# A change to a kernel

A Trainium2 kernel in Tile. Each change is traced through the code before it is run; then its result is given, and at the end why.

## The inputs

From the reference program:

~~~python
D_MODEL = 1024
BATCH = 1
SEQ = 256
DEPTH = 1
MEM_LEN = 256
DA_HEADS = 8
DA_DK = D_MODEL // (2 * DA_HEADS)
DA_DV = 2 * DA_DK
Q_BLOCK = 128
RET_HEADS = 4
RET_DV = D_MODEL // RET_HEADS
RET_DK = RET_DV // 2
RET_CHUNK = 128
MEM_HEADS = 4
MEM_DH = D_MODEL // MEM_HEADS
N_BRANCH = 3
BRANCH_W = D_MODEL
N_GROUPS = 4
EXPERTS_PER_GROUP = 4
N_EXPERTS = N_GROUPS * EXPERTS_PER_GROUP
EXPERT_TOPK = 2
D_FF_EXPERT = D_MODEL // 2
DEEPNORM_ALPHA = (2.0 * DEPTH) ** 0.25
DEEPNORM_BETA = (8.0 * DEPTH) ** -0.25
EPS = 1e-5
SPLIT_SIZES = (DA_HEADS * 2 * DA_DK, DA_HEADS * 2 * DA_DK, DA_HEADS * DA_DV,
               RET_HEADS * RET_DK, RET_HEADS * RET_DK, RET_HEADS * RET_DV, RET_HEADS * RET_DV,
               MEM_HEADS * MEM_DH, N_BRANCH * D_MODEL)
SPLIT_POINTS = tuple(int(v) for v in np.cumsum(SPLIT_SIZES)[:-1])
IN_WIDTH = int(sum(SPLIT_SIZES))
VALUE_SLOTS = (2, 5)
kernel_name = 'hybrid_diffattn_retention_memxattn_hmoe_deepnorm'
~~~

The reference program's inputs, by name, type and shape:

~~~text
x: float32 [1, 256, 1024]
mem: float32 [1, 256, 1024]
w_in: float32 [1, 1024, 10240]
b_gate: float32 [1, 3072]
w_mem_kv: float32 [1, 1024, 2048]
da_lambda: float32 [1, 4, 64]
da_norm_g: float32 [1, 128]
ret_gn_g: float32 [1, 1024]
ret_gn_b: float32 [1, 1024]
w_branch: float32 [1, 3, 1024, 1024]
w_o: float32 [1, 1024, 1024]
ln1_g: float32 [1, 1024]
ln1_b: float32 [1, 1024]
w_rg: float32 [1, 1024, 4]
b_rg: float32 [1, 4]
w_re: float32 [1, 1024, 16]
b_re: float32 [1, 16]
w1: float32 [1, 16, 1024, 512]
w3: float32 [1, 16, 1024, 512]
w2: float32 [1, 16, 512, 1024]
ln2_g: float32 [1, 1024]
ln2_b: float32 [1, 1024]
~~~

## The kernel

This version passes the check below. Parts that the changes do not touch are left out, as marked.

~~~python
import math
from contextlib import ExitStack
import concourse.bass as bass
import concourse.tile as tile
from concourse import mybir
from concourse._compat import with_exitstack
from concourse.masks import make_identity
F32 = mybir.dt.float32
F32R = mybir.dt.float32r
BF16 = mybir.dt.bfloat16
I32 = mybir.dt.int32
AF = mybir.ActivationFunctionType
OP = mybir.AluOpType
AX = mybir.AxisListType
PSUM = bass.MemoryType.PSUM
T, D = 256, 1024
KC = D // 128
NT = T // 128
ALPHA = 2.0 ** 0.25
EPS = 1e-5
LAM0 = 0.2
DA_H, RET_H, MEM_H = 8, 4, 4
NE = 16
FF = 512
SLOTS = 64
BIG = 1e30
RAW_BUFS = 7
HL_BUFS = 4
AHEAD = (5,) * 16
RW = (3, 4, 5)
G0 = (4, 6, 5, 7)
LO = 1
GATHER = (10, 13, 17, 21, 25, 28, 32, 34)
BACK = (37, 40, 45, 50)
BACK0 = (48, 50, 52, 56)
PROD = 8
WARM = (8, 8, 28)
FALLBACK = True
class Weights:
    def __init__(self, nc, pools, halves, plain=(), pieces={}):
        self.nc = nc
        self.raw_p, self.hl_p, self.region = pools
        self.halves = halves
        self.plain = set(plain)
        self.pieces = pieces
        self.n = 2 * len(halves)
        self.raw, self.hl, self.where = {}, {}, {}
        self.loaded = 0
        self.ready = 0
        self.copied = 0
        self.reach = self.n
        self.done = 0
        self.lent = set()
    def load(self, where=None, parts=1):
        if self.loaded == len(self.halves) or (where is not None and where not in self.lent):
            return
        i = self.loaded
        parts = self.pieces.get(i, parts)
        if where is None:
            t = self.raw_p.tile([128, 4, 512], F32, name="raw")
        else:
            t = self.region(where, [128, 4, 512], name="lraw")
        for v, src in self.halves[i]:
            d = v(t)
            n = src.shape[1]
            s = max(1, n // parts)
            for k in range(0, n, s):
                self.nc.sync.dma_start(d[:, k:k + s], src[:, k:k + s])
        self.raw[i], self.where[i] = t, where
        self.loaded += 1
    def lend(self, where):
        self.lent.add(where)
        self.load(where)
    def take_back(self, where):
        self.lent.discard(where)
    def free(self, i):
        del self.raw[i]
        self.load(self.where[i])
    def view(self, j):
        return self.raw[j // 2][:, 2 * (j % 2):2 * (j % 2) + 2, :]
    def copy(self, limit):
        while self.copied < min(self.n, self.done + self.reach) and len(self.hl) < limit and self.copied // 2 in self.raw:
            j = self.copied
            self.copied += 1
            if j // 2 in self.plain:
                continue
            hi = self.hl_p.tile([128, 2, 512], F32R, name="hi")
            lo = self.hl_p.tile([128, 2, 512], F32R, name="lo")
            self.nc.scalar.copy(hi, self.view(j))
            self.hl[j] = (hi, lo)
    def rest(self, count, eng=None):
        while self.ready < self.copied and count > 0:
            j = self.ready
            self.ready += 1
            if j // 2 in self.plain:
                continue
            count -= 1
            hi, lo = self.hl[j]
            (eng or self.nc.vector).tensor_sub(lo, self.view(j), hi)
            if j % 2 == 1:
                self.free(j // 2)
    def fill(self, limit):
        self.rest(self.n)
        while True:
            c = self.copied
            self.copy(min(limit, len(self.hl) + 1))
            self.rest(self.n)
            if self.copied == c:
                return
    def parts(self, j):
        return (self.view(j),) if j // 2 in self.plain else self.hl[j]
    def used(self, j):
        self.done = j + 1
        if j // 2 in self.plain:
            if j % 2 == 1:
                self.free(j // 2)
        else:
            del self.hl[j]
def half_views(w):
    v = w.rearrange("(k p) n -> p k n", p=128)
    n = v.shape[1]
    return [[(lambda t: t, v[:, i:i + 4, :])] for i in range(0, n, 4)]
def down_halves(w2):
    v = w2.rearrange("(k p) n -> p k n", p=128)
    return [[(lambda t: t.rearrange("p (k m) n -> p k (m n)", m=2), v[:, i:i + 2, :])] for i in range(0, 4, 2)]
# ... lines 126 to 145 left out
):
    nc = tc.nc
    ctx.enter_context(tc.manual_schedule())
    consts = ctx.enter_context(tc.tile_pool(name="consts", bufs=1))
    reg = ctx.enter_context(tc.tile_pool(name="reg", bufs=1))
    raw_p = ctx.enter_context(tc.tile_pool(name="rawp", bufs=RAW_BUFS))
    hl_p = ctx.enter_context(tc.tile_pool(name="hlp", bufs=HL_BUFS))
    work = ctx.enter_context(tc.tile_pool(name="work", bufs=2))
    tags = {"mp": ("wA", 3), "daz": ("wA", 3), "sig": ("wB", 3), "mpT": ("wB", 3), "daT": ("wC", 2), "dao": ("wC", 2),
            "daa": ("wD", 2)}
    def temp(shape, name, dt=F32):
        tag, bufs = tags[name]
        return work.tile(shape, dt, name=name, tag=tag, bufs=bufs)
    small = ctx.enter_context(tc.tile_pool(name="small", bufs=2))
    psum = ctx.enter_context(tc.tile_pool(name="psum", bufs=4, space=PSUM))
    def region(i, shape, dt=F32, name="r"):
        return reg.tile(shape, dt, name=f"{name}_{i}", tag=f"R{i}")
    def bank(tag, shape, bufs=4):
        t = psum.tile([128, 512], F32, name=tag, tag=tag, bufs=bufs)
        if shape is None:
            return t
        a, b = shape
        return t.rearrange("p (a b) -> p a b", a=a)
# ... lines 169 to 172 left out
    def block(w, c0):
        return half_views(w[:, c0:c0 + 512])
    def add(kind, g, src, c0):
        names.append((kind, g))
        halves.extend(block(src, c0))
# ... lines 178 to 199 left out
    halves += [wo_l[0], wo_r[0], wo_l[1], wo_r[1]]
    ups = [block(w1[0, e], 0) + block(w3[0, e], 0) for e in range(NE)]
    downs = [down_halves(w2[0, e]) for e in range(NE)]
    plain = []
    halves += ups[0]
    for e in range(NE):
        if e + 1 < NE:
            halves += ups[e + 1]
        plain += [len(halves) + h for h in range(2)]
        halves += downs[e]
    W = Weights(nc, (raw_p, hl_p, region), halves, plain, {len(halves) - 1: 2})
    cols_t = consts.tile([128, 24 + 8 + 8 + 1 + 16], F32, name="cols_t")
    mraw = raw_p.tile([128, KC, T], F32, name="raw")
    mv_ = memT.rearrange("(k p) t -> p k t", p=128)
    nc.sync.dma_start(mraw[:, 0:2], mv_[:, 0:2])
    W.load(parts=2)
    for k in range(2, KC, 2):
        nc.sync.dma_start(mraw[:, k:k + 2], mv_[:, k:k + 2])
    W.load(parts=2)
    xraw = raw_p.tile([128, KC, T], F32, name="raw")
    nc.sync.dma_start(xraw, xT.rearrange("(k p) t -> p k t", p=128))
    for _ in range(RAW_BUFS - 4):
        W.load()
    nc.scalar.dma_start(cols_t, cols)
    lam_t = temp([128, 4, 64], "daz")
    nc.scalar.dma_start(lam_t, bass.AP(tensor=da_lambda.tensor, offset=da_lambda.offset, ap=[[0, 128], [1, 256]]))
    br_t = consts.tile([128, 20], F32, name="br_t")
    nc.scalar.dma_start(br_t, bass.AP(tensor=b_r.tensor, offset=b_r.offset, ap=[[0, 128], [1, 20]]))
    def split_to(hi, lo, src, step):
        n = src.shape[1]
        for k in range(0, n, step):
            nc.scalar.copy(hi[:, k:k + step], src[:, k:k + step])
            nc.vector.tensor_sub(lo[:, k:k + step], src[:, k:k + step], hi[:, k:k + step])
    junk = consts.tile([128, 128], F32, name="junk")
    nc.gpsimd.memset(junk, 1.0)
    nc.scalar.activation(junk[:, 0:1], junk[:, 0:1], AF.Exp)
    mh = region(2, [128, KC, T], F32R, "mh")
    ml = region(3, [128, KC, T], F32R, "ml")
    split_to(mh[:, 0:2], ml[:, 0:2], mraw[:, 0:2], 2)
    W.fill(1)
    split_to(mh[:, 2:4], ml[:, 2:4], mraw[:, 2:4], 2)
    W.fill(2)
    split_to(mh[:, 4:8], ml[:, 4:8], mraw[:, 4:8], 2)
    W.fill(4)
    xh = region(0, [128, KC, T], F32R, "xh")
    xl = region(1, [128, KC, T], F32R, "xl")
    split_to(xh, xl, xraw, 2)
    del mraw, xraw
    W.load()
    W.load()
    W.fill(HL_BUFS)
    ident = consts.tile([128, 128], F32, name="ident")
    make_identity(nc, ident)
    fold = consts.tile([128, SLOTS], F32, name="fold")
    nc.vector.tensor_add(fold, ident[:, 0:SLOTS], ident[:, SLOTS:128])
    ident_r = consts.tile([128, 128], F32R, name="ident_r")
    nc.vector.tensor_copy(ident_r, ident)
    dist = reg.tile([128, 384], F32, name="dist", tag="dist")
    nc.gpsimd.iota(dist[:, 0:256], pattern=[[-1, 256]], base=128, channel_multiplier=1, allow_small_or_imprecise_dtypes=True)
    nc.gpsimd.affine_select(out=dist[:, 0:256], in_=dist[:, 0:256], pattern=[[-1, 256]], compare_op=OP.is_ge,
                            fill=BIG, base=128, channel_multiplier=1)
    nc.gpsimd.tensor_copy(dist[:, 256:384], dist[:, 128:256])
    rel = temp([128, 256], "daa")
    nc.gpsimd.iota(rel, pattern=[[1, 256]], base=0, channel_multiplier=-1, allow_small_or_imprecise_dtypes=True)
    nc.gpsimd.affine_select(out=rel, in_=rel, pattern=[[1, 256]], compare_op=OP.is_ge, fill=1e5, base=0,
                            channel_multiplier=-1)
    decay = reg.tile([128, RET_H, 256], F32, name="decay", tag="sel")
    for h in range(RET_H):
        nc.scalar.activation(decay[:, h, :], rel, AF.Exp, scale=math.log(1.0 - 2.0 ** (-5.0 - h)))
    before = consts.tile([128, 128], BF16, name="before")
    nc.gpsimd.memset(before, 1.0)
    nc.gpsimd.affine_select(out=before, in_=before, pattern=[[1, 128]], compare_op=OP.is_gt, fill=0.0, base=0,
                            channel_multiplier=-1)
    ones = consts.tile([128, 128], BF16, name="ones")
    nc.gpsimd.memset(ones, 1.0)
    lower = consts.tile([128, 4, 4], F32, name="lower")
    nc.gpsimd.memset(lower, 1.0)
    nc.gpsimd.affine_select(out=lower, in_=lower, pattern=[[1, 4], [-1, 4]], compare_op=OP.is_gt, fill=0.0, base=0,
                            channel_multiplier=0)
    mhalf = consts.tile([128, 2], F32, name="mhalf")
    nc.gpsimd.memset(mhalf, -0.5)
    slot1 = consts.tile([128, SLOTS], F32, name="slot1")
    nc.gpsimd.iota(slot1, pattern=[[1, SLOTS]], base=1, channel_multiplier=0, allow_small_or_imprecise_dtypes=True)
    lprod = temp([128, 2, 64], "daT")
    nc.vector.tensor_mul(lprod, lam_t[:, 0:4:2, :], lam_t[:, 1:4:2, :])
    lsum = small.tile([128, 2], F32, name="lsum", bufs=1)
    nc.vector.reduce_sum(lsum, lprod, axis=AX.X)
    lexp = small.tile([128, 2], F32, name="lexp", bufs=1)
    nc.scalar.activation(lexp, lsum, AF.Exp)
    neglam = consts.tile([128, 1], F32, name="neglam")
    nc.vector.tensor_sub(neglam, lexp[:, 1:2], lexp[:, 0:1])
    nc.vector.tensor_scalar(neglam, neglam, -LAM0, None, op0=OP.add)
    mm = {}
    def stationary(j, first, hi, lo, ah, al, k0):
        if first:
            mm[j // 4] = [bank("mm", (2, 256)) for _ in range(2)]
        for kk in range(2):
            k = k0 + kk
            for c in range(4):
                p = mm[j // 4][c // 2][:, c % 2, :]
                cs = slice(c * 128, c * 128 + 128)
                for i, (w, a) in enumerate(((hi, ah), (hi, al), (lo, ah))):
                    nc.tensor.matmul(p, w[:, kk, cs], a[:, k, :], start=(k == 0 and i == 0 and c % 2 == 0),
                                     stop=(k == KC - 1 and i == 2), skip_group_check=True)
    def moving(j, first, hi, lo, ah, al, k0):
        if first:
            mm[j // 4] = [bank("mm", None) for _ in range(2)]
        for kk in range(2):
            k = k0 + kk
            for t in range(NT):
                p = mm[j // 4][t]
                ts = slice(t * 128, t * 128 + 128)
                for i, (w, a) in enumerate(((hi, ah), (lo, ah), (hi, al))):
                    nc.tensor.matmul(p, a[:, k, ts], w[:, kk, :], start=(k == 0 and i == 0),
                                     stop=(k == KC - 1 and i == 2))
    R = {}
    R["mk"] = region(4, [128, KC, T], name="mk")
    R["mq"] = region(6, [128, KC, T], name="mq")
    R["mv"] = region(5, [128, NT, D], name="mv")
    def copy_out(dst, src, scale, eng):
        if eng == 0:
            nc.scalar.activation(dst, src, AF.Copy, scale=scale)
        elif scale == 1.0:
            nc.vector.tensor_copy(dst, src)
        else:
            nc.vector.tensor_scalar(dst, src, scale, None, op0=OP.mult)
    def evac_T(key, g, banks, scale):
        for i, p in enumerate(banks):
            c = 4 * g + 2 * i
            copy_out(R[key][:, c:c + 2, :], p, scale, i)
    def evac_rows(key, g, banks):
        for t, p in enumerate(banks):
            copy_out(R[key][:, t, 512 * g:512 * g + 512], p, 1.0, t)
    def evac(kind, g, banks):
# ... lines 334 to 358 left out
        elif kind[0] == "b":
            n = int(kind[1])
            for i, p in enumerate(banks):
                c = slice(4 * g + 2 * i, 4 * g + 2 * i + 2)
                if n == 2:
                    nc.vector.tensor_mul(R["merged"][:, c, :], R["gate"][:, c, :], p)
                else:
                    s = temp([128, 2, 256], "sig")
                    nc.vector.tensor_mul(s, R["gate"][:, c, :], p)
                    nc.vector.tensor_add(R["merged"][:, c, :], R["merged"][:, c, :], s)
                if n == 1:
                    nc.scalar.copy(R["oh"][:, c, :], R["merged"][:, c, :])
                    nc.vector.tensor_sub(R["ol"][:, c, :], R["merged"][:, c, :], R["oh"][:, c, :])
    side = {}
    def at(slot, f, *a):
        side.setdefault(slot, []).append((f, a))
    def rsqrt_eps(dst, src, scale=1.0):
        nc.vector.tensor_scalar(dst, src, scale, EPS, op0=OP.mult, op1=OP.add)
        nc.gpsimd.tensor_tensor(dst, dst, mhalf[:, 0:dst.shape[1]], op=OP.pow)
    M = {}
    def mem_scores(h, t):
        if t == 0:
            M[h, "s"] = bank("sd", (2, 256))
        for i in range(2):
            nc.tensor.matmul(M[h, "s"][:, t, :], R["mq"][:, 2 * h + i, t * 128:t * 128 + 128],
                             R["mk"][:, 2 * h + i, :], start=(i == 0), stop=(i == 1))
    def mem_max(h):
        s = M[h, "s"]
        st = M[h, "st"] = small.tile([128, 4, 2], F32, name="mst")
        nc.vector.reduce_max(st[:, 0, :], s, axis=AX.X)
        nc.vector.tensor_scalar(st[:, 1, :], st[:, 0, :], -1.0, None, op0=OP.mult)
    def mem_exp(h):
        s, st = M.pop((h, "s")), M[h, "st"]
        p = M[h, "p"] = temp([128, 2, 256], "mp")
        for t in range(NT):
            nc.scalar.activation(p[:, t, :], s[:, t, :], AF.Exp, bias=st[:, 1, t:t + 1], accum_out=st[:, 2, t:t + 1])
    def mem_norm(h):
        p, st = M[h, "p"], M.pop((h, "st"))
        nc.vector.reciprocal(st[:, 3, :], st[:, 2, :])
        for t in range(NT):
            nc.vector.tensor_scalar(p[:, t, :], p[:, t, :], st[:, 3, t:t + 1], None, op0=OP.mult)
    def mem_transpose(h):
        p = M.pop((h, "p"))
        b = bank("sd", (2, 256))
        for m in range(2):
            for t in range(NT):
                nc.tensor.transpose(b[:, m, t * 128:t * 128 + 128], p[:, t, m * 128:m * 128 + 128], ident)
        pT = temp([128, 2, 256], "mpT")
        nc.scalar.copy(pT, b)
        M[h, "pT"] = pT
    def mem_av(h, e):
        if e == 0:
            M[h, "y"] = bank("sd", (2, 256))
        for m in range(2):
            c = 256 * h + 128 * e
            nc.tensor.matmul(M[h, "y"][:, e, :], R["mv"][:, m, c:c + 128], M[h, "pT"][:, m, :],
                             start=(m == 0), stop=(m == 1))
        if e == 1:
            y = M.pop((h, "y"))
            if h == 0:
                R["ym"] = region(7, [128, KC, T], name="ym")
            nc.vector.tensor_copy(R["ym"][:, 2 * h:2 * h + 2, :], y)
    A = {}
    slopes = [2.0 ** (-8.0 * (h + 1.0) / DA_H) for h in range(DA_H)]
    def da_scores(h):
        s = [bank("sd", None) for _ in range(2)]
        for c in range(2):
            ps = slice(64 * c, 64 * c + 64)
            nc.tensor.matmul(s[c][:, 0:256], R["dq"][ps, h, 128:256], R["dk"][ps, h, :], start=True, stop=True)
        for c in range(2):
            ps = slice(64 * c, 64 * c + 64)
            nc.tensor.matmul(s[c][:, 256:384], R["dq"][ps, h, 0:128], R["dk"][ps, h, 0:128], start=True, stop=True)
        z = temp([128, 2, 384], "daz")
        for c in range(2):
            nc.vector.scalar_tensor_tensor(z[:, c, :], dist, -slopes[h], s[c][:, 0:384], op0=OP.mult, op1=OP.add)
        A[h, "z"] = z
    def da_max(h):
        z = A[h, "z"]
        st = A[h, "st"] = small.tile([128, 4, 4], F32, name="dst")
        nc.vector.reduce_max(st[:, 0, 0:2], z[:, :, 0:256], axis=AX.X)
        nc.vector.reduce_max(st[:, 0, 2:4], z[:, :, 256:384], axis=AX.X)
        nc.vector.tensor_scalar(st[:, 1, :], st[:, 0, :], -1.0, None, op0=OP.mult)
    def da_exp(h):
        z, st = A[h, "z"], A[h, "st"]
        for i in range(4):
            ks = slice(0, 256) if i < 2 else slice(256, 384)
            nc.scalar.activation(z[:, i % 2, ks], z[:, i % 2, ks], AF.Exp, bias=st[:, 1, i:i + 1],
                                 accum_out=st[:, 2, i:i + 1])
    def da_combine(h):
        z, st = A.pop((h, "z")), A.pop((h, "st"))
        nc.vector.reciprocal(st[:, 3, :], st[:, 2, :])
        nc.vector.tensor_scalar(st[:, 0, 0:4:2], st[:, 3, 1:4:2], neglam, None, op0=OP.mult)
        a = temp([128, 384], "daa")
        for t, ks in ((0, slice(0, 256)), (1, slice(256, 384))):
            nc.vector.tensor_scalar(a[:, ks], z[:, 1, ks], st[:, 0, 2 * t:2 * t + 1], None, op0=OP.mult)
            nc.vector.scalar_tensor_tensor(a[:, ks], z[:, 0, ks], st[:, 3, 2 * t:2 * t + 1], a[:, ks],
                                           op0=OP.mult, op1=OP.add)
        A[h, "a"] = a
    def da_transpose(h):
        a = A.pop((h, "a"))
        b = bank("sd", None)
        for i in range(3):
            nc.tensor.transpose(b[:, i * 128:i * 128 + 128], a[:, i * 128:i * 128 + 128], ident)
        aT = temp([128, 384], "daT")
        nc.scalar.copy(aT, b[:, 0:384])
        A[h, "aT"] = aT
    def da_av(h):
        aT = A.pop((h, "aT"))
        vs = slice(128 * h, 128 * h + 128)
        b = bank("sd", None)
        nc.tensor.matmul(b[:, 0:128], aT[:, 256:384], R["dv"][:, 0, vs], start=True, stop=True)
        for m in range(2):
            nc.tensor.matmul(b[:, 128:256], aT[:, 128 * m:128 * m + 128], R["dv"][:, m, vs], start=(m == 0),
                             stop=(m == 1))
        st = small.tile([128, 2], F32, name="dss")
        for t in range(NT):
            nc.scalar.activation(junk, b[:, 128 * t:128 * t + 128], AF.Square, accum_out=st[:, t:t + 1])
        A[h, "av"], A[h, "ss"] = b, st
    def da_rms(h):
        rs = A[h, "rs"] = small.tile([128, 2], F32, name="drs")
        rsqrt_eps(rs, A.pop((h, "ss")), 1.0 / 128)
    def da_scale(h):
        b, rs = A.pop((h, "av")), A.pop((h, "rs"))
        o = A[h, "o"] = temp([128, 2, 128], "dao")
        for t in range(NT):
            nc.vector.tensor_scalar(o[:, t, :], b[:, 128 * t:128 * t + 128], rs[:, t:t + 1], None, op0=OP.mult)
    def da_out(h):
        o = A.pop((h, "o"))
        b = bank("sd", None)
        for t in range(NT):
            nc.tensor.transpose(b[:, 128 * t:128 * t + 128], o[:, t, :], ident)
        if h == 0:
            R["yd"] = region(6, [128, KC, T], name="yd")
        nc.vector.tensor_scalar(R["yd"][:, h, :], b[:, 0:256], cols_t[:, 40:41], 1.0 - LAM0, op0=OP.mult, op1=OP.mult)
    G = {}
    def ret_scores(h):
        b = bank("sd", None)
        nc.tensor.matmul(b[:, 0:256], R["rk"][:, h, 0:128], R["rq"][:, h, :], start=True, stop=True)
        nc.tensor.matmul(b[:, 256:384], R["rk"][:, h, 128:256], R["rq"][:, h, 128:256], start=True, stop=True)
        s = temp([128, 384], "daa")
        nc.vector.tensor_mul(s[:, 0:256], b[:, 0:256], decay[:, h, :])
        nc.vector.tensor_mul(s[:, 256:384], b[:, 256:384], decay[:, h, 0:128])
        G[h, "s"] = s
    def ret_av(h):
# ... lines 503 to 508 left out
        mv = G[h, "mv"] = small.tile([128, 2, 2], F32, name="bnm")
        rs = G[h, "rs"] = small.tile([128, 2], F32, name="bnr")
        for t in range(NT):
            bs = small.tile([128, 6], F32, name="bns")
# ... lines 513 to 516 left out
    def ret_norm(h):
        b, mv, rs = G.pop((h, "av")), G.pop((h, "mv")), G.pop((h, "rs"))
        o = G[h, "o"] = temp([128, 2, 256], "mp")
        for t in range(NT):
            nc.vector.tensor_scalar(o[:, t, :], b[:, t, :], mv[:, t, 0:1], rs[:, t:t + 1], op0=OP.subtract,
                                    op1=OP.mult)
    def ret_out(h):
        o = G.pop((h, "o"))
        b = bank("sd", (2, 256))
        for e in range(2):
            for t in range(NT):
                nc.tensor.transpose(b[:, e, t * 128:t * 128 + 128], o[:, t, e * 128:e * 128 + 128], ident)
        if h == 0:
            R["yr"] = region(7, [128, KC, T], name="yr")
        for e in range(2):
            c = 2 * h + e
            nc.scalar.activation(R["yr"][:, c, :], b[:, e, :], AF.Identity, scale=cols_t[:, 24 + c:25 + c],
                                 bias=cols_t[:, 32 + c:33 + c])
    def late_loads():
        R["xt"] = region(5, [128, NT, D], name="xt")
        nc.gpsimd.dma_start(R["xt"], x[0].rearrange("(t p) d -> p t d", p=128))
        R["ln1"] = region(4, [128, 2, D], name="ln1")
        nc.gpsimd.dma_start(R["ln1"], bass.AP(tensor=ln.tensor, offset=ln.offset, ap=[[0, 128], [1, 2 * D]]))
        R["wr"] = temp([128, KC, 20], "daa")
        nc.gpsimd.dma_start(R["wr"], w_r.rearrange("(k p) n -> p k n", p=128))
    wsum = consts.tile([128, 2, 20], F32, name="wsum")
    def router_scale():
        wrg = R["wrg"] = reg.tile([128, KC, 2, 20], F32, name="wrg", tag="dist")
        for n in range(2):
            c = 41 + 8 * n
            nc.vector.tensor_mul(wrg[:, :, n, :], R["wr"], cols_t[:, c:c + 8, None].to_broadcast([128, KC, 20]))
    def router_sums():
        b = bank("sd", None)
        nc.gpsimd.memset(junk, 1.0)
        for k in range(KC):
            nc.tensor.matmul(b[:, 0:40], junk, R["wrg"][:, k].rearrange("p a n -> p (a n)"), start=(k == 0),
                             stop=(k == KC - 1))
        nc.vector.tensor_copy(wsum, b[:, 0:40].rearrange("p (a n) -> p a n", a=2))
        nc.vector.tensor_add(wsum[:, 1, :], wsum[:, 1, :], br_t)
    slot = {}
    for gi, (kind, g) in enumerate(names):
        slot[kind, g] = 4 * gi
    def done(kind, g):
        return slot[kind, g] + 4
    for h in range(MEM_H):
        s = done("mv", 0) + 4 * h if h < 2 else done("mv", 1) + 4 * (h - 2)
        at(s, mem_scores, h, 0)
        at(s + 1, mem_scores, h, 1)
# ... lines 565 to 570 left out
    for h in range(DA_H):
        s = done("dv", 0) + 3 * h if h < 4 else done("dv", 1) + 3 * (h - 4)
        for d, f in enumerate((da_scores, da_max, da_exp, da_combine, da_transpose, da_av, da_rms, da_scale, da_out)):
            at(s + d, f, h)
# ... lines 575 to 578 left out
    at(slot["b0", 0], late_loads)
    at(slot["g1", 0], router_scale)
    at(slot["g1", 0] + 2, router_sums)
    def split_y(key, k):
        if k == 0:
            R["fh"] = region(8, [128, KC, T], F32R, name="fh")
            R["fl"] = region(9, [128, KC, T], F32R, name="fl")
        src = R[key]
        nc.scalar.copy(R["fh"][:, k:k + 2, :], src[:, k:k + 2, :])
        nc.vector.tensor_sub(R["fl"][:, k:k + 2, :], src[:, k:k + 2, :], R["fh"][:, k:k + 2, :])
    for key, b in (("ym", "b2"), ("yd", "b0"), ("yr", "b1")):
        for i in range(4):
            at(slot[b, 0] - 7 + i, split_y, key, 2 * i)
    def start_group(kind, g):
# ... lines 593 to 605 left out
        elif kind == "b1":
            R["oh"] = region(0, [128, KC, T], F32R, "oh")
            R["ol"] = region(1, [128, KC, T], F32R, "ol")
    nproj = 4 * len(names)
    for j in range(nproj):
        kind, g = names[j // 4]
        first = j % 4 == 0
        if first:
            start_group(kind, g)
        hi, lo = W.parts(j)
        if kind[0] == "m" and kind != "mq":
            ah, al = mh, ml
        elif kind[0] == "b":
            ah, al = R["fh"], R["fl"]
        else:
            ah, al = xh, xl
        f = moving if kind in ("mv", "dv", "rv") else stationary
        f(j, first, hi, lo, ah, al, 2 * (j % 4))
        W.used(j)
        if j % 4 == 3:
            evac(kind, g, mm.pop(j // 4))
        W.fill(HL_BUFS)
        for fn, a in side.pop(j, []):
            fn(*a)
    assert not side
    xt, ln1, wrg = R["xt"], R["ln1"], R["wrg"]
    z = [[bank("mm", None) for _ in range(2)] for _ in range(NT)]
    x1 = region(6, [128, NT, D], name="x1")
    x1h = region(8, [128, NT, D], F32R, "x1h")
    x1l = region(9, [128, NT, D], F32R, "x1l")
    preT = region(2, [128, KC, T], name="preT")
    L = small.tile([128, NT, 20], F32, name="L", bufs=1)
    def wo_mm(i, t):
        hi, lo = W.parts(nproj + i)
        hf = (i // 2) % 2
        for kk in range(2):
            k = 4 * (i // 4) + 2 * (i % 2) + kk
            ts = slice(t * 128, t * 128 + 128)
            for n, (w, a) in enumerate(((hi, R["oh"]), (lo, R["oh"]), (hi, R["ol"]))):
                nc.tensor.matmul(z[t][hf], a[:, k, ts], w[:, kk, :], start=(k == 0 and n == 0),
                                 stop=(k == KC - 1 and n == 2))
    def ln_stats(src, prep=None):
        st = small.tile([128, 2, 6], F32, name="lnst")
        mv = small.tile([128, 2], F32, name="lnmv")
        rs = small.tile([128, 1], F32, name="lnrs")
        for h in range(2):
            if prep:
                prep(h)
            nc.vector.bn_stats(st[:, h, :], src[h])
        nc.vector.bn_aggr(mv, st)
        rsqrt_eps(rs, mv[:, 1:2])
        return mv, rs
    def halves_of(a):
        return [a[:, 0:512], a[:, 512:1024]]
    def ln1_stats(t):
        v = halves_of(xt[:, t])
        return ln_stats(v, lambda h: nc.vector.scalar_tensor_tensor(v[h], v[h], ALPHA, z[t][h], op0=OP.mult, op1=OP.add))
    lb = [None, None]
    def pre_T(t, h):
        b = bank("sd", (4, 128))
        for i in range(4):
            k = 4 * h + i
            nc.tensor.transpose(b[:, i, :], xt[:, t, k * 128:k * 128 + 128], ident)
        nc.scalar.copy(preT[:, 4 * h:4 * h + 4, t * 128:t * 128 + 128], b)
    def raw_logits(t, h):
        if h == 0:
            lb[t] = bank("sd", None)
        for k in range(4 * h, 4 * h + 4):
            nc.tensor.matmul(lb[t][:, 0:20], preT[:, k, t * 128:t * 128 + 128], wrg[:, k, 0, :], start=(k == 0),
                             stop=(k == KC - 1))
    def logits(t, mv, rs):
        nrs = small.tile([128, 1], F32, name="nrs")
        nc.vector.tensor_scalar(nrs, rs, -1.0, None, op0=OP.mult)
        q = small.tile([128, 20], F32, name="lq")
        nc.vector.scalar_tensor_tensor(q, wsum[:, 0, :], mv[:, 0:1], lb[t][:, 0:20], op0=OP.mult, op1=OP.subtract)
        nc.vector.scalar_tensor_tensor(L[:, t, :], q, nrs, wsum[:, 1, :], op0=OP.mult, op1=OP.add)
    def warm(n):
        wp = bank("sd", None)
        for i in range(n):
            nc.tensor.matmul(wp[:, 0:128], ones, ones, start=True, stop=True)
    nc.scalar.activation(junk[:, 0:1], cols_t[:, 0:1], AF.Exp)
    nc.vector.tensor_scalar(junk, ident, ALPHA, None, op0=OP.mult)
    for i in range(4):
        for t in range(NT):
            wo_mm(i, t)
        W.used(nproj + i)
        W.fill(HL_BUFS)
    for r in (7, 3):
        W.lend(r)
    W.take_back(3)
    for i in range(4, 8):
        wo_mm(i, 0)
    g1, b1 = halves_of(ln1[:, 0]), halves_of(ln1[:, 1])
    s0 = ln1_stats(0)
    d, v = halves_of(x1[:, 0]), halves_of(xt[:, 0])
    for h in range(2):
        nc.vector.scalar_tensor_tensor(d[h], v[h], s0[0][:, 0:1], g1[h], op0=OP.subtract, op1=OP.mult)
    for h in range(2):
        nc.vector.scalar_tensor_tensor(d[h], d[h], s0[1], b1[h], op0=OP.mult, op1=OP.add)
    for i in range(4, 8):
        wo_mm(i, 1)
        W.used(nproj + i)
        if i == 5:
            pre_T(0, 0)
        elif i == 6:
            pre_T(0, 1)
            raw_logits(0, 0)
        if i < 6:
            W.copy(HL_BUFS)
            W.rest(1, nc.gpsimd)
    W.lend(0)
    W.lend(1)
    raw_logits(0, 1)
    def x1_parts(t, h, eng):
        hs = slice(512 * h, 512 * h + 512)
        nc.scalar.copy(x1h[:, t, hs], x1[:, t, hs])
        if eng:
            eng.tensor_sub(x1l[:, t, hs], x1[:, t, hs], x1h[:, t, hs])
    x1_parts(0, 0, None)
    x1_parts(0, 1, nc.gpsimd)
    s1 = ln1_stats(1)
    logits(0, *s0)
    nc.vector.tensor_sub(x1l[:, 0, 0:512], x1[:, 0, 0:512], x1h[:, 0, 0:512])
    acc = [None, None]
    def acc_init(t):
        acc[t] = [bank("mm", None) for _ in range(2)]
        for h in range(2):
            nc.tensor.matmul(acc[t][h], junk, x1[:, t, 512 * h:512 * h + 512], start=True, stop=True)
    pre_T(1, 0)
    warm(WARM[0])
    pre_T(1, 1)
    raw_logits(1, 0)
    raw_logits(1, 1)
    acc_init(0)
    shift1 = small.tile([128, 1], F32, name="shift")
    nc.vector.scalar_tensor_tensor(shift1, s1[0][:, 0:1], -1.0, s1[1], op0=OP.mult, op1=OP.mult)
    d, v = halves_of(x1[:, 1]), halves_of(xt[:, 1])
    W.copy(HL_BUFS)
    nc.scalar.activation(d[0], v[0], AF.Identity, scale=s1[1], bias=shift1)
    logits(1, *s1)
    nc.gpsimd.tensor_mul(d[0], d[0], g1[0])
    nc.gpsimd.tensor_add(d[0], d[0], b1[0])
    W.copy(HL_BUFS)
    x1_parts(1, 0, nc.gpsimd)
    warm(WARM[1])
    def st_tile(shape, name, dt=F32):
        return small.tile(shape, dt, name=name, bufs=1)
    Lg = L.rearrange("p t (g i) -> p (t g) i", i=4)
    vi = Lg[:, :, :, None].to_broadcast([128, 10, 4, 4])
    vj = Lg[:, :, None, :].to_broadcast([128, 10, 4, 4])
    gt = temp([128, 10, 4, 4], "daT")
    eq = temp([128, 10, 4, 4], "daa")
    nc.vector.tensor_tensor(eq, vj, vi, op=OP.is_equal)
    nc.vector.tensor_tensor(gt, vj, vi, op=OP.is_gt)
    nc.vector.tensor_mul(eq, eq, lower[:, None, :, :].to_broadcast([128, 10, 4, 4]))
    nc.vector.tensor_add(gt, gt, eq)
    rank = st_tile([128, NT, 5, 4], "rank")
    nc.vector.reduce_sum(rank.rearrange("p t g i -> p (t g) i"), gt, axis=AX.X)
    goh = st_tile([128, NT, 4], "goh")
    nc.vector.tensor_scalar(goh, rank[:, :, 0, :], 0.0, None, op0=OP.is_equal)
    Am = st_tile([128, NT, 4, 4], "Am", BF16)
    for t in range(NT):
        nc.vector.scalar_tensor_tensor(Am[:, t], rank[:, t, 1:5, :], 2.0, goh[:, t, :, None].to_broadcast([128, 4, 4]),
                                       op0=OP.is_lt, op1=OP.mult)
    Af = Am.rearrange("p t g e -> p t (g e)")
    pb = bank("sd", None)
    nc.tensor.matmul(pb[:, 0:16], before, Af[:, 0, :], start=True, stop=True)
    nc.tensor.matmul(pb[:, 16:32], ones, Af[:, 0, :], start=True, stop=False)
    nc.tensor.matmul(pb[:, 16:32], before, Af[:, 1, :], start=False, stop=True)
    nc.tensor.matmul(pb[:, 32:48], ones, Af[:, 0, :], start=True, stop=False)
    nc.tensor.matmul(pb[:, 32:48], ones, Af[:, 1, :], start=False, stop=True)
    warm(WARM[2])
    place = consts.tile([128, NT, NE], F32, name="place")
    nc.vector.scalar_tensor_tensor(place, pb[:, 0:32].rearrange("p (t e) -> p t e", t=NT), 1.0, Af, op0=OP.add,
                                   op1=OP.mult)
    counts = consts.tile([128, NE + 1], I32, name="counts")
    Cw = consts.tile([128, NT, NE, 2], F32R, name="Cw")
    cnt_f = st_tile([128, NE + 1], "cnt_f")
    nc.vector.tensor_copy(cnt_f[:, 0:NE], pb[:, 32:48])
    Q = {}
    def weights_1():
        gmax = st_tile([128, NT], "gmax")
        nc.vector.reduce_max(gmax, L[:, :, 0:4], axis=AX.X)
        o = temp([128, 2, NT, 4, 4], "dao")
        for t in range(NT):
            for n in range(2):
                nc.vector.scalar_tensor_tensor(o[:, n, t], rank[:, t, 1:5, :], float(n),
                                               goh[:, t, :, None].to_broadcast([128, 4, 4]), op0=OP.is_equal,
                                               op1=OP.mult)
        of = Q["o"] = o.rearrange("p n t g e -> p n t (g e)")
        gex = Q["gex"] = st_tile([128, NT, 4], "gex")
        nc.vector.tensor_sub(gex, L[:, :, 0:4], gmax[:, :, None].to_broadcast([128, NT, 4]))
        nc.scalar.activation(gex, gex, AF.Exp)
        ev = Q["ev"] = temp([128, 2, NT, 16], "dao")
        for n in range(2):
            nc.vector.tensor_mul(ev[:, n], of[:, n], L[:, :, 4:20])
        top = st_tile([128, 2, NT], "top")
        nc.vector.reduce_sum(top, ev, axis=AX.X)
        e2 = Q["e2"] = st_tile([128, NT], "e2")
        nc.vector.tensor_sub(e2, top[:, 1], top[:, 0])
        nc.scalar.activation(e2, e2, AF.Exp)
    def weights_2():
        nc.vector.reduce_max(cnt_f[:, NE:], cnt_f[:, 0:NE], axis=AX.X)
        gsum = st_tile([128, NT], "gsum")
        nc.vector.reduce_sum(gsum, Q["gex"], axis=AX.X)
        nc.vector.tensor_copy(counts, cnt_f)
        den = st_tile([128, NT], "den")
        nc.vector.scalar_tensor_tensor(den, Q["e2"], 1.0, gsum, op0=OP.add, op1=OP.mult)
        cc = Q["cc"] = st_tile([128, 2, NT], "cc")
        nc.vector.reciprocal(cc[:, 0], den)
        nc.vector.tensor_mul(cc[:, 1], cc[:, 0], Q["e2"])
    def weights_3():
        of, ev, cc = Q["o"], Q["ev"], Q["cc"]
        for n in range(2):
            nc.vector.tensor_mul(ev[:, n], of[:, n], cc[:, n, :, None].to_broadcast([128, NT, 16]))
        nc.vector.tensor_add(ev[:, 0], ev[:, 0], ev[:, 1])
        nc.vector.tensor_copy(Cw[:, :, :, 0], ev[:, 0])
        nc.vector.tensor_sub(Cw[:, :, :, 1], ev[:, 0], Cw[:, :, :, 0])
    B = {}
    def batch_select(key, entries):
        s = reg.tile([128, NT, 4, 2, SLOTS], F32R, name="sel", tag="sel")
        if entries[0][0] != entries[1][0]:
            e0 = entries[0][0]
            for t in range(NT):
                nc.vector.tensor_tensor(s[:, t, :, 0, :], slot1[:, None, :].to_broadcast([128, 4, SLOTS]),
                                        place[:, t, e0:e0 + 4, None].to_broadcast([128, 4, SLOTS]), op=OP.is_equal)
        else:
            for i, (e, base) in enumerate(entries):
                q = small.tile([128, NT], F32, name="plc")
                nc.vector.tensor_scalar(q, place[:, :, e], -float(base), None, op0=OP.add)
                nc.vector.tensor_tensor(s[:, :, i, 0, :], slot1[:, None, :].to_broadcast([128, NT, SLOTS]),
                                        q[:, :, None].to_broadcast([128, NT, SLOTS]), op=OP.is_equal)
        B[key, "S"] = s
    pair_regions = (2, 4, 3)
    def batch_gather(key, i):
        if (key, "xg", 0) not in B:
            for n in range(2):
                r = pair_regions[(2 * key + n) % 3]
                B[key, "xg", n] = region(r, [128, KC, 2, 2, SLOTS], F32R, "xg")
        k0, part = 2 * (i // 2), i % 2
        src = x1l if part else x1h
        s = B[key, "S"]
        b = bank("sd", (2, 256))
        for kk in range(2):
            k = k0 + kk
            for t in range(NT):
                nc.tensor.matmul(b[:, kk, :], src[:, t, k * 128:k * 128 + 128], s[:, t, :, 0, :], start=(t == 0),
                                 stop=(t == 1))
        v = b.rearrange("p k (e s) -> p k e s", e=4)
        for n in range(2):
            dst = B[key, "xg", n][:, k0:k0 + 2, :, part, :]
            if key == 0 and n == 1 and i in G0:
                nc.vector.tensor_copy(dst, v[:, :, 2 * n:2 * n + 2, :])
            else:
                nc.scalar.copy(dst, v[:, :, 2 * n:2 * n + 2, :])
    c_ring = st_tile([128, 8], "cring")
    def batch_dup(key):
        for t in range(NT):
            nc.gpsimd.tensor_copy(B[key, "S"][:, t, :, 1, :], B[key, "S"][:, t, :, 0, :])
    def batch_back(key, i, e):
        s = B[key, "S"].rearrange("p t e a s -> p t e (a s)")
        b = bank("sd", None)
        for t in range(NT):
            nc.tensor.matmul(b[:, t * 128:t * 128 + 128], s[:, t, i, :], ident_r, start=True, stop=True)
        for t in range(NT):
            nc.tensor.matmul(b[:, 256:258], s[:, t, i, :], Cw[:, t, e, :], start=(t == 0), stop=(t == 1))
        B[key, "ST", i] = E["st"][:, 4 * (key % 2) + i, :]
        nc.scalar.copy(B[key, "ST", i], b[:, 0:256])
        n = 4 * (key % 2) + i
        B[key, "c", i] = c_ring[:, n:n + 1]
        nc.vector.reduce_sum(B[key, "c", i], b[:, 256:258], axis=AX.X)
    y_ring = region(5, [128, 2, 2, 512], F32R, "y")
    E = {"ny": 0}
    def up(wq, j0, key, i, name, extra=None):
        p = bank("sd", None)
        for q in range(4):
            ws = wq.parts(j0 + q)
            for kk in range(2):
                k = 2 * q + kk
                a = B[key, "xg", i // 2][:, k, i % 2].rearrange("p a s -> p (a s)")
                for n, w in enumerate(ws):
                    nc.tensor.matmul(p, a, w[:, kk, :], start=(k == 0 and n == 0), stop=(k == KC - 1 and n == 1))
            wq.used(j0 + q)
            if q == 3:
                r = temp([128, 512], name)
                nc.scalar.copy(r, p)
            if extra:
                extra(q)
            wq.fill(HL_BUFS)
        return r
    def fold_T(p, r, n):
        for f in range(4):
            nc.tensor.matmul(p[:, f, 64 * n:64 * n + 64], r[:, f * 128:f * 128 + 128], fold, start=True, stop=True)
    def hidden(p):
        sh = temp([128, 4, SLOTS], "dao")
        hm = temp([128, 4, SLOTS], "daa")
        def product():
            nc.scalar.activation(sh, p[:, :, 0:SLOTS], AF.Silu)
            nc.vector.tensor_mul(hm, sh, p[:, :, SLOTS:128])
        return hm, product
    def down(wq, j0, hm, c, extra=None):
# ... lines 907 to 909 left out
        for k in range(4):
# ... lines 911 to 915 left out
            if k == 3:
                nc.scalar.activation(y[:, 0], p, AF.Copy, scale=c)
                nc.vector.scalar_tensor_tensor(y[:, 1], p, c, y[:, 0], op0=OP.mult, op1=OP.subtract)
            if extra:
                extra(k)
            wq.fill(HL_BUFS)
        return y
    def scatter(y, st):
        for t in range(NT):
            for n in range(2):
                for m in range(2):
                    rs = slice(64 * m, 64 * m + 64)
                    nc.tensor.matmul(acc[t][m], st[rs, t * 128:t * 128 + 128], y[rs, n, :], start=False, stop=True,
                                     skip_group_check=True)
    late = {}
    def when(e, s, f, *a):
        late.setdefault(12 * e + s, []).append((f, a))
    def pieces(e, s0):
        def f(q):
            for fn, a in late.pop(12 * e + s0 + q, []):
                fn(*a)
        return f
    for b in range(4):
        first = 4 * b - 4
        if b:
            when(first, 9, batch_select, b, [(4 * b + i, 0) for i in range(4)])
            for i, n in enumerate(GATHER):
                when(first, n, batch_gather, b, i)
            when(first, 30, batch_dup, b)
        for i in range(4):
            when(first, (BACK if b else BACK0)[i], batch_back, b, i, 4 * b + i)
    batch_select(0, [(i, 0) for i in range(4)])
    nc.vector.scalar_tensor_tensor(d[1], v[1], s1[0][:, 0:1], g1[1], op0=OP.subtract, op1=OP.mult)
    nc.vector.scalar_tensor_tensor(d[1], d[1], s1[1], b1[1], op0=OP.mult, op1=OP.add)
    x1_parts(1, 1, nc.vector)
    for i in (0, 2, 1, 3):
        batch_gather(0, i)
    W.rest(LO)
    for i in (4, 6, 5, 7):
        batch_gather(0, i)
    batch_dup(0)
    W.fill(HL_BUFS)
    for s, f in zip(RW, (weights_1, weights_2, weights_3)):
        when(-1, s, f)
    j = nproj + 8
    def last_init():
        acc_init(1)
        E["st"] = region(6, [128, 8, T], F32R, "st")
    def up_both(wq, j0, key, i, early, extra=(None, None)):
        r = up(wq, j0, key, i, "mp", extra[0])
        p = bank("sd", (4, 128))
        for f, a in early:
            f(*a)
        fold_T(p, r, 0)
        r = up(wq, j0 + 4, key, i, "mpT", extra[1])
        fold_T(p, r, 1)
        return p
    hid, product = hidden(up_both(W, j, 0, 0, [(last_init, ())], (pieces(-1, 0), pieces(-1, 4))))
    j += 8
    product()
    prev = None
    for e in range(NE):
        W.reach = AHEAD[e]
        nxt = None
        if e + 1 < NE:
            n = (e + 1) // 4, (e + 1) % 4
            pT = up_both(W, j, *n, [(scatter, prev)] if prev else [], (pieces(e, 0), pieces(e, 4)))
            j += 8
            nxt, product = hidden(pT)
            when(e, PROD, product)
        if e == 13:
            ln2 = region(2, [128, 2, D], name="ln2")
            nc.gpsimd.dma_start(ln2, bass.AP(tensor=ln.tensor, offset=ln.offset + 2 * D, ap=[[0, 128], [1, 2 * D]]))
        y = down(W, j, hid, B[e // 4, "c", e % 4], pieces(e, 8))
        j += 4
        if e + 1 == NE:
            scatter(*prev)
        prev = (y, B[e // 4, "ST", e % 4])
        hid = nxt
    scatter(*prev)
    assert j == W.n and not late
    if FALLBACK:
        most = nc.values_load(counts[0:1, NE:NE + 1], min_val=0, max_val=T)
        with tc.If(most > SLOTS, preferred_fallthrough_block=False):
            for e in range(NE):
                cnt = nc.values_load(counts[0:1, e:e + 1], min_val=0, max_val=T)
                with tc.If(cnt > SLOTS, preferred_fallthrough_block=False):
# ... lines 1003 to 1009 left out
                    for i in range(1, 4):
                        wq = Weights(nc, (raw_p, hl_p, region), ups[e] + downs[e], (4, 5))
                        for _ in range(RAW_BUFS):
                            wq.load()
                        wq.fill(HL_BUFS)
                        hid, product = hidden(up_both(wq, 0, key, i, ()))
                        product()
# ... lines 1017 to 1020 left out
    shift = small.tile([128, 1], F32, name="shift")
    nc.vector.scalar_tensor_tensor(shift, s0[0][:, 0:1], -1.0, s0[1], op0=OP.mult, op1=OP.mult)
    s1 = ln_stats(acc[1])
    def half(h):
        return slice(512 * h, 512 * h + 512)
    for h in range(2):
        nc.scalar.activation(acc[0][h], acc[0][h], AF.Identity, scale=s0[1], bias=shift)
        nc.vector.tensor_mul(f[:, 0, half(h)], acc[0][h], ln2[:, 0, half(h)])
        nc.gpsimd.tensor_add(f[:, 0, half(h)], f[:, 0, half(h)], ln2[:, 1, half(h)])
        nc.sync.dma_start(out[0, 0:128, half(h)], f[:, 0, half(h)])
    for h in range(2):
        nc.vector.scalar_tensor_tensor(acc[1][h], acc[1][h], s1[0][:, 0:1], ln2[:, 0, half(h)], op0=OP.subtract,
                                       op1=OP.mult)
        nc.vector.scalar_tensor_tensor(f[:, 1, half(h)], acc[1][h], s1[1], ln2[:, 1, half(h)], op0=OP.mult, op1=OP.add)
        nc.scalar.dma_start(out[0, 128:256, half(h)], f[:, 1, half(h)])
def kernel(**inputs):
# ... lines 1037 to 1052 left out
    for name, a in feeds.items():
        a = np.ascontiguousarray(a)
        arrays[f"in_{name}_dram"] = a
        args.append(nc.dram_tensor(f"in_{name}_dram", a.shape, mybir.dt.from_np(a.dtype), kind="ExternalInput").ap())
    args.append(nc.dram_tensor("out_0_dram", (1, T, D), F32, kind="ExternalOutput").ap())
# ... lines 1058 to 1062 left out
~~~

## The check

Each version is built for the chip and then run in the instruction-level simulator with its race detector on. The run must end, and the outputs must be finite and agree with the reference within bounds. A version can fail by a data race, a semaphore race, a deadlock, NaN or inf, wrong values, a read of memory that it has not written, or a refusal by the build. The simulator fills memory that was never written with NaN and refuses most reads of bytes that still belong to an earlier tile. Tile gives a tile its slot at its first write; tiles of one tag take their slots in the order in which the code first writes them, while other ready work may be reordered; a deadlock over slots is found when the kernel is built. The race detector takes semaphore waits and drains, with what follows from them, as order. Queue order serves between TensorE's matmuls and transposes, except in the row-tile case below; on another engine it does not order a compute instruction's write after an earlier compute instruction's read, whatever the distance. It also counts as data races, when nothing orders them, two engines on one PSUM bank and 32-partition quadrant, reads included; two matmuls from different row tiles of one tiling mode into one bank and quadrant; and two Pool instructions in which different Q7 cores both read or both write the same 16 partitions, the cores being counted from each operand's start partition. A wait on an engine's compute instruction covers its earlier compute instructions. Most reads of SBUF or PSUM bytes last written under another tensor's name are refused, padding included.

## Change 1, to the kernel above

~~~diff
--- before.py
+++ after.py
@@ -24,12 +24,13 @@
 FF = 512
 SLOTS = 64
 BIG = 1e30
-RAW_BUFS = 7
+RAW_BUFS = 8
 HL_BUFS = 4
 AHEAD = (5,) * 16
 RW = (3, 4, 5)
 G0 = (4, 6, 5, 7)
 LO = 1
+POOL = (0, 1, 4, 6)
 GATHER = (10, 13, 17, 21, 25, 28, 32, 34)
 BACK = (37, 40, 45, 50)
 BACK0 = (48, 50, 52, 56)
@@ -43,6 +44,7 @@
         self.halves = halves
         self.plain = set(plain)
         self.pieces = pieces
+        self.pool = ()
         self.n = 2 * len(halves)
         self.raw, self.hl, self.where = {}, {}, {}
         self.loaded = 0
@@ -88,7 +90,7 @@
             lo = self.hl_p.tile([128, 2, 512], F32R, name="lo")
             self.nc.scalar.copy(hi, self.view(j))
             self.hl[j] = (hi, lo)
-    def rest(self, count, eng=None):
+    def rest(self, count):
         while self.ready < self.copied and count > 0:
             j = self.ready
             self.ready += 1
@@ -96,7 +98,8 @@
                 continue
             count -= 1
             hi, lo = self.hl[j]
-            (eng or self.nc.vector).tensor_sub(lo, self.view(j), hi)
+            eng = self.nc.gpsimd if j in self.pool else self.nc.vector
+            eng.tensor_sub(lo, self.view(j), hi)
             if j % 2 == 1:
                 self.free(j // 2)
     def fill(self, limit):
@@ -252,8 +255,6 @@
     make_identity(nc, ident)
     fold = consts.tile([128, SLOTS], F32, name="fold")
     nc.vector.tensor_add(fold, ident[:, 0:SLOTS], ident[:, SLOTS:128])
-    ident_r = consts.tile([128, 128], F32R, name="ident_r")
-    nc.vector.tensor_copy(ident_r, ident)
     dist = reg.tile([128, 384], F32, name="dist", tag="dist")
     nc.gpsimd.iota(dist[:, 0:256], pattern=[[-1, 256]], base=128, channel_multiplier=1, allow_small_or_imprecise_dtypes=True)
     nc.gpsimd.affine_select(out=dist[:, 0:256], in_=dist[:, 0:256], pattern=[[-1, 256]], compare_op=OP.is_ge,
@@ -629,6 +630,7 @@
             fn(*a)
     assert not side
     xt, ln1, wrg = R["xt"], R["ln1"], R["wrg"]
+    W.pool = [nproj + 8 + i for i in POOL]
     z = [[bank("mm", None) for _ in range(2)] for _ in range(NT)]
     x1 = region(6, [128, NT, D], name="x1")
     x1h = region(8, [128, NT, D], F32R, "x1h")
@@ -685,6 +687,9 @@
             nc.tensor.matmul(wp[:, 0:128], ones, ones, start=True, stop=True)
     nc.scalar.activation(junk[:, 0:1], cols_t[:, 0:1], AF.Exp)
     nc.vector.tensor_scalar(junk, ident, ALPHA, None, op0=OP.mult)
+    late_t = reg.tile([128, 192], F32R, name="late", tag="dist")
+    ident_r = late_t[:, 0:128]
+    nc.vector.tensor_copy(ident_r, ident)
     for i in range(4):
         for t in range(NT):
             wo_mm(i, t)
@@ -712,7 +717,7 @@
             raw_logits(0, 0)
         if i < 6:
             W.copy(HL_BUFS)
-            W.rest(1, nc.gpsimd)
+            W.rest(1)
     W.lend(0)
     W.lend(1)
     raw_logits(0, 1)
@@ -723,6 +728,7 @@
             eng.tensor_sub(x1l[:, t, hs], x1[:, t, hs], x1h[:, t, hs])
     x1_parts(0, 0, None)
     x1_parts(0, 1, nc.gpsimd)
+    W.copy(3)
     s1 = ln1_stats(1)
     logits(0, *s0)
     nc.vector.tensor_sub(x1l[:, 0, 0:512], x1[:, 0, 0:512], x1h[:, 0, 0:512])
@@ -740,8 +746,8 @@
     shift1 = small.tile([128, 1], F32, name="shift")
     nc.vector.scalar_tensor_tensor(shift1, s1[0][:, 0:1], -1.0, s1[1], op0=OP.mult, op1=OP.mult)
     d, v = halves_of(x1[:, 1]), halves_of(xt[:, 1])
-    W.copy(HL_BUFS)
     nc.scalar.activation(d[0], v[0], AF.Identity, scale=s1[1], bias=shift1)
+    nc.vector.scalar_tensor_tensor(d[1], v[1], s1[0][:, 0:1], g1[1], op0=OP.subtract, op1=OP.mult)
     logits(1, *s1)
     nc.gpsimd.tensor_mul(d[0], d[0], g1[0])
     nc.gpsimd.tensor_add(d[0], d[0], b1[0])
@@ -779,7 +785,7 @@
     nc.vector.scalar_tensor_tensor(place, pb[:, 0:32].rearrange("p (t e) -> p t e", t=NT), 1.0, Af, op0=OP.add,
                                    op1=OP.mult)
     counts = consts.tile([128, NE + 1], I32, name="counts")
-    Cw = consts.tile([128, NT, NE, 2], F32R, name="Cw")
+    Cw = late_t[:, 128:192].rearrange("p (t e n) -> p t e n", t=NT, e=NE)
     cnt_f = st_tile([128, NE + 1], "cnt_f")
     nc.vector.tensor_copy(cnt_f[:, 0:NE], pb[:, 32:48])
     Q = {}
@@ -945,7 +951,6 @@
         for i in range(4):
             when(first, (BACK if b else BACK0)[i], batch_back, b, i, 4 * b + i)
     batch_select(0, [(i, 0) for i in range(4)])
-    nc.vector.scalar_tensor_tensor(d[1], v[1], s1[0][:, 0:1], g1[1], op0=OP.subtract, op1=OP.mult)
     nc.vector.scalar_tensor_tensor(d[1], d[1], s1[1], b1[1], op0=OP.mult, op1=OP.add)
     x1_parts(1, 1, nc.vector)
     for i in (0, 2, 1, 3):
~~~

### Trace

**Step 1. The hunks.**
- `RAW_BUFS` 7 to 8: one more "raw" slot of 4×512×4 = 8192 B per partition. `POOL = (0, 1, 4, 6)` is new.
- `self.pool = ()`: a new attribute.
- `rest` loses `eng`; the engine is chosen by `j in self.pool`.
- The consts tile `ident_r` (512 B) and its early Vector copy go.
- `W.pool` becomes `nproj` + 8, 9, 12, 14.
- `late_t`, [128, 192] F32R, tag "dist", is made before the wo loop, and `ident_r = late_t[:, 0:128]` is written there by Vector.
- `W.rest(1, nc.gpsimd)` becomes `W.rest(1)`.
- `W.copy(3)` is added after `x1_parts(0, 1, ...)`; one `W.copy(HL_BUFS)` before the `d[0]` activation goes.
- The first `d[1]` operation moves earlier.
- `Cw` becomes `late_t[:, 128:192]` in place of a 256 B consts tile.

**Step 2. Space.** Per partition, in bytes, small tiles rounded to 32:
- R0 to R9: 10 × 8192 = 81920. Raw: 8 × 8192 = 65536. hi and lo: 2 × 4 × 4096 = 32768. Sum 180224.
- work: wA 3 × 3072 = 9216, wB 3 × 2048 = 6144, wC 2 × 1536 = 3072, wD 2 × 1536 = 3072. Sum 21504.
- "dist" max(1536, 1280, 768) = 1536 and "sel" 4096. Sum 5632.
- consts now: 256 + 96 + 512 + 512 + 256 + 256 + 256 + 64 + 32 + 256 + 32 + 160 + 128 + 96 = 2912.
- small, from printed tiles: about 1984.

The total is 212256 against 208 KiB = 212992, the usable figure of the Trainium skill's SBUF page, itself marked approximate. It leaves a few hundred bytes. With the two consts tiles kept (768 B) it would be over, which explains why they moved. Unprinted lines might hold another tile, but the printed sum fits.

**Step 3. Raw loads.** Slots go to `mraw`, two loads, `xraw`, then `RAW_BUFS - 4` = 4 loads: eight in all. After `del mraw, xraw` two more loads follow. In the fallback `wq.load()` runs eight times over 4 + 2 = 6 halves; `if self.loaded == len(self.halves)` makes the last two no-ops. Indices are sound.

**Step 4. `rest` and `pool`.** Do the engines match the hi/lo pairs? After i = 3 the four hl entries are `nproj`+4 to +7. At i = 4 `used` leaves three, `W.copy(HL_BUFS)` takes +8 and `rest(1)` finds it in the pool: GpSimd. At i = 5 the same happens for +9, as before the change. The loop's i = 6 and 7 leave +8 and +9 in `hl`. `W.copy(3)` adds +10 on ScalarE; the remaining `W.copy(HL_BUFS)` adds +11. `W.rest(LO)` subtracts +10 on Vector and `fill` takes +11. Later +12 and +14 go to GpSimd, with SBUF operands only: `view` of a raw tile, `hi`, `lo`. GpSimd's bar concerns PSUM, so these are legal. Each `tensor_sub` precedes the `parts` read of its `lo`, and the tiles are tracked. No fault.

**Step 5. The moved `d[1]`.** It reads `v[1]` (written by `ln1_stats(1)`), `s1[0]` and `g1[1]`, and writes the second half of `x1[:, 1]`. `x1` is written already for t = 0, so its slot is held. The second `d[1]` operation and `x1_parts(1, 1, ...)` still follow, and `acc_init(1)` comes later in `last_init`. Nothing else reads these bytes between. It closes.

**Step 6. `late_t` as an operand.** `ident_r` is read as a [128, 128] moving operand in `batch_back`; `Cw` as [128, 2] slices. Both are F32R and both are written by Vector (`tensor_copy(ident_r, ident)`, then `weights_3`). 64 = 2·16·2, so the rearrange has the right count. No unwritten byte is read: `weights_3` runs in slot 5 of the piece list of e = -1, before the first `batch_back` at slot 12·(-4)+48 = 0, which is e = 0. The form is sound.

**Step 7. Who holds the "dist" slot when `late_t` is first written?** The tag lies in pool `reg` with `bufs=1`. First writers in order: `dist` (iota), then `wrg` in `router_scale` (`tag="dist"`), then `late_t`. `dist` is last read in `da_scores`, which already had to finish before `router_scale`. So at the new copy the slot belongs to `wrg`.

Is `wrg` finished with there? `router_sums` is past, but `raw_logits` reads it too: `preT[:, k, ...], wrg[:, k, 0, :]`. Its four calls are `raw_logits(0, 0)` at i = 6 of the third wo loop, `raw_logits(0, 1)` after the lends, and `raw_logits(1, 0)`, `raw_logits(1, 1)` after `pre_T(1, 1)`. All stand below `nc.vector.tensor_copy(ident_r, ident)`. `wrg` is also still named by `R["wrg"]` and the local `wrg`. One slot has to serve two tiles whose lives overlap in the code.

**Step 8. Following the wait.** The copy on Vector may start only when `wrg` is released, thus after PE's `raw_logits(1, 1)`. That needs `preT` for t = 1, written by `nc.scalar.copy` in `pre_T(1, 1)`, whose transposes read `xt[:, 1]` after `ln1_stats(1)`. `ln1_stats(1)` is Vector work: `scalar_tensor_tensor(v[h], v[h], ALPHA, ...)`, `bn_stats`, `bn_aggr`. Also `raw_logits(0, 0)` needs `ln1_stats(0)`, again on Vector. Both stand after the copy on Vector's queue, which is strict FIFO in the Trainium skill's PSUM page. So copy waits for `raw_logits`, which waits for Vector work queued behind the copy: a cycle.

Could the builder put the copy later on Vector? Nothing needs `ident_r` until `batch_back`, so a scheduler free to pass over it would have a valid order. The kernel, however, enters `tc.manual_schedule()`, whose name says that the written order holds; its exact rule is not printed. This is the one escape.

**Step 9. The alternative reading.** If the slot were given without waiting, `raw_logits` would read `wrg` bytes overwritten under `late`: columns 0 to 127 of `late_t` cover wrg's first 512 B, that is k = 0 to 2 and part of k = 3. Such a read is refused. With release tied to all accessors, the wait is met first.

**Step 10. Weighing.** Space fits narrowly, and the pool split, the copy count and the moved `d[1]` are sound. The deciding fault is `late_t` taking the single "dist" slot while `wrg` still has four reads ahead. With the code's order kept on Vector it is a certain cycle, expected to be found at the build as a deadlock over slots. A pass would require the copy to be reordered behind `raw_logits(1, 1)`.

Verdict before the run: it deadlocks (chance of passing: 14 in 100).

### Result

The version deadlocked.

~~~text
DeadlockException: Deadlock detected!
Tile late_4240 (needed by I-4241, InstTensorCopy from kernel.py::692) is waiting for a slot of tag 'dist' of pool 'reg' (bufs=1); all of that tag's slots are held by wrg_3731.
Tile raw_4274 (needed by I-4275, InstDMACopy from kernel.py::70) is waiting for a slot of tag 'raw' (without tag= or offset=, a tile's tag is its name) of pool 'rawp' (bufs=8); all of that tag's slots are held by raw_3762, raw_3843, raw_3907, raw_3969, raw_4031, raw_4099, raw_4159, raw_4227.
Tile hi_4358 (needed by I-4360, InstTensorCopy from kernel.py::91) is waiting for a slot of tag 'hi' (without tag= or offset=, a tile's tag is its name) of pool 'hlp' (bufs=4); all of that tag's slots are held by hi_4254, hi_4270, hi_4288, hi_4304.
If the tiles on a line above must be live at the same time, raise bufs= for their tag or give some of them another tag.
  line 1063, in kernel: with tile.TileContext(nc) as tc:
~~~

## Trying a fix

Steps 7 and 8 already found this fault. Tile late_4240, first written by I-4241 at line 692, wants the only 'dist' slot, held by wrg_3731; the raw_4274 and hi_4358 lines follow from the stalled Vector queue. The first write must come after `raw_logits(1, 1)`, beside `Cw`, still before any reader.

~~~diff
--- before.py
+++ after.py
@@ -688,7 +688,4 @@
     nc.scalar.activation(junk[:, 0:1], cols_t[:, 0:1], AF.Exp)
     nc.vector.tensor_scalar(junk, ident, ALPHA, None, op0=OP.mult)
-    late_t = reg.tile([128, 192], F32R, name="late", tag="dist")
-    ident_r = late_t[:, 0:128]
-    nc.vector.tensor_copy(ident_r, ident)
     for i in range(4):
         for t in range(NT):
@@ -786,4 +783,7 @@
                                    op1=OP.mult)
     counts = consts.tile([128, NE + 1], I32, name="counts")
+    late_t = reg.tile([128, 192], F32R, name="late", tag="dist")
+    ident_r = late_t[:, 0:128]
+    nc.vector.tensor_copy(ident_r, ident)
     Cw = late_t[:, 128:192].rearrange("p (t e n) -> p t e n", t=NT, e=NE)
     cnt_f = st_tile([128, NE + 1], "cnt_f")
~~~

The copy now follows `logits(1, *s1)` on Vector, which already needs the last `wrg` read, so its wait adds no cycle; `batch_back` and `weights_3` come later. Space is unchanged. The hidden risk is the eighth raw slot: region 3 now likely lends to the second down half of expert 0, still read by TensorE at k = 3, after the gather at slot 10 is written. That wait looks one-way, from ScalarE to TensorE. A pass is likely. Chance of passing: 80 in 100.

The patched version passed the check.

The pass confirms that the early first write was the fault and that the moved copy closes no new cycle; the patched version was not run on a chip. The patch cures the fault, and all else in the change stays. It gives up only the early copy. A place just below `logits(1, *s1)` should serve as well. When the half in region 3 is read for the last time rests partly on the left-out body of `down`, and no run tested that alone.

## Why change 1 failed

The deciding rule is in the message: a tile whose tag has one slot waits while another tile holds it. That Vector keeps the written order under `tc.manual_schedule()` is likely; its rule is not printed. In the kernel before the change `ident_r` and `Cw` had their own tiles in `consts`, so writing `ident_r` early waited for no reader of `wrg`.

On a chip. The build stops while the instructions are being ordered, so no program exists and nothing reaches a chip.

The trace in hindsight. Steps 7 and 8 decided it, and both hold: four `raw_logits` reads lay ahead, and the circle closed through Vector. The result bears on step 8's open doubt about `tc.manual_schedule()`: the copy was not moved behind `raw_logits(1, 1)`, and the patched version, which writes it there, passed. Step 7's order of `da_scores` before `router_scale` rested on left-out names, and step 9 was hypothetical, not run. Recounted, the 212256 B total holds. The message's raw and hi lines point to a shorter way round, through the `lo` subtractions in `W.fill`, which the trace did not follow.

To carry over. When a tile is moved onto a tag with `bufs=1`, list every later use of the tile that holds the slot and check that none of them depends on the new tile's first write or on work queued behind it on the same engine.
